# A change to a kernel

A Trainium2 kernel in raw Bass. Each change is traced through the code before it is run; then its result is given, and at the end why.

## The inputs

From the reference program:

~~~python
D_MODEL = 1024
BATCH = 1
SEQ = 1024
DEPTH = 1
DEC_BATCH = 8
DEC_SEQ = 16
PAST_LEN = 256
CHUNK = 64
MIX_W = D_MODEL // 2
HEAD_DIM = 64
LRU_BLOCKS = MIX_W // HEAD_DIM
LRU_BD = MIX_W // LRU_BLOCKS
LRU_CONV = 4
LRU_C = 8.0
SWA_HEADS = MIX_W // HEAD_DIM
SWA_KV = max(1, SWA_HEADS // 4)
WINDOW = 128
WINDOW_CHUNKS = WINDOW // CHUNK
RWKV_HEADS = MIX_W // HEAD_DIM
RWKV_HD = HEAD_DIM
W_LORA = 64
A_LORA = 64
G_LORA = 128
RWKV_COLS = 3 * MIX_W + W_LORA + A_LORA + G_LORA
RWKV_SPLITS = [MIX_W, 2 * MIX_W, 3 * MIX_W, 3 * MIX_W + W_LORA, 3 * MIX_W + W_LORA + A_LORA]
N_BRANCH = 3
SWA_COLS = (SWA_HEADS + 2 * SWA_KV) * HEAD_DIM
IN_COLS = 2 * MIX_W + SWA_COLS + RWKV_COLS + N_BRANCH * D_MODEL
IN_SPLITS = [MIX_W, 2 * MIX_W, 2 * MIX_W + SWA_COLS, 2 * MIX_W + SWA_COLS + RWKV_COLS]
N_MEM = 256
X_HEADS = 4
X_HD = D_MODEL // X_HEADS
D_FF = 11 * D_MODEL // 4
FFN_CONV = 3
RMS_EPS = 1e-6
GN_EPS = 64e-5
NEG = -1e30
~~~

## The kernel

This version passes the check below. Parts that the changes do not touch are left out, as marked.

~~~python
from contextlib import ExitStack
import numpy as np
import concourse.bass as bass
from concourse import mybir
F32 = mybir.dt.float32
F32R = mybir.dt.float32r
ALU = mybir.AluOpType
ACT = mybir.ActivationFunctionType
AX = mybir.AxisListType
P = 128
D = 1024
KD = D // P
SEQ = 1024
NB, NS = 8, 16
T = SEQ + NB * NS
TC = 384
NTC = T // TC
TT = T // P
MIX = 512
KM = MIX // P
NH, HD = 8, 64
CH = 64
NCH = SEQ // CH
FF = 2816
KF = FF // P
NMEM = 256
XH, XHD = 4, 256
# ... lines 28 to 69 left out
    def sb(self, name, shape, dt=F32):
        return self.ctx.enter_context(self.nc.sbuf_tensor(f"{self.name}_{name}", shape, dt))
    def banks(self, n=8):
# ... lines 73 to 77 left out
class Product:
    def __init__(self, st, tag, kt, pairs, weights, xh, xl, banks, tc=TC, ntc=NTC, bufs=None):
        self.st, self.kt, self.pairs, self.w = st, kt, pairs, weights
        self.xh, self.xl, self.tc, self.ntc = xh, xl, tc, ntc
        self.bank = [banks[:ntc], banks[ntc:2 * ntc]]
        self.raw, self.hi, self.lo = bufs or Product.buffers(st, kt, tag)
# ... lines 84 to 89 left out
    def buffers(st, kt, tag):
        return tuple([st.sb(f"{tag}_{n}{s}", [P, kt, P], dt) for s in range(2)]
                     for n, dt in (("raw", F32), ("hi", F32R), ("lo", F32R)))
# ... lines 93 to 99 left out
    def split_hi(self, act, p, s):
# ... lines 101 to 103 left out
        act.copy(self.hi[s][:, 0:self.kt], self.raw[s][:, 0:self.kt]).then_inc(self.rounded, 1)
    def split_lo(self, dve, p, s):
        dve.wait_ge(self.rounded, p * 2 + (s + 1))
        dve.tensor_tensor(self.lo[s][:, 0:self.kt], self.raw[s][:, 0:self.kt],
# ... lines 108 to 124 left out
    def products(self, pe):
        def tile(p, s, wait):
# ... lines 127 to 129 left out
            passes = ((self.hi, self.xh), (self.lo, self.xh), (self.hi, self.xl))
# ... lines 131 to 143 left out
class Norm:
    def __init__(self, st, tag, xt, gain, xh, xl, ones, banks, tc=TC, ntc=NTC, kd=KD, bufs=None):
        self.xt, self.gain, self.xh, self.xl, self.ones, self.banks = xt, gain, xh, xl, ones, banks
# ... lines 147 to 155 left out
    def scalar(self, act):
# ... lines 157 to 163 left out
        for c in range(self.ntc):
            act.wait_ge(self.summed, self.kd * (c + 1))
            act.activation(self.rs[:, self.cols(c)], self.banks[c][:, 0:self.tc], ACT.Sqrt,
                           scale=1.0 / D, bias=self.eps[:, 0:1]).then_inc(self.rooted, 1)
        if self.xh is not None:
            for i in range(self.ntc * self.kd):
                c, k = divmod(i, self.kd)
                act.wait_ge(self.normed, i + 1)
                act.copy(self.xh[:, k, self.cols(c)], self.xn[:, i % 2, 0:self.tc]).then_inc(self.rounded, 1)
# ... lines 173 to 205 left out
def stage_in_projection(nc, env, io):
    with Stage(nc, "inproj") as st:
        banks = st.banks()
# ... lines 209 to 219 left out
        with nc.Block() as block:
# ... lines 221 to 232 left out
            def _(act):
# ... lines 234 to 237 left out
                def evac(p, s):
                    if not (isinstance(p, int) and p == 0):
                        act.wait_ge(stored[s], p * 16)
                    for c in range(NTC):
                        act.wait_ge(prod.ready, (p * 2 + s) * NTC + (c + 1))
                        act.copy(out[s][:, c * TC:(c + 1) * TC], prod.bank[s][c][:, 0:TC]).then_inc(prod.used, 1)
# ... lines 244 to 259 left out
def stage_lru(nc, env, io):
    with Stage(nc, "lru") as st:
        banks = st.banks()
# ... lines 263 to 269 left out
        S = st.sem
# ... lines 271 to 275 left out
        with nc.Block() as block:
# ... lines 277 to 304 left out
            def _(act):
# ... lines 306 to 308 left out
                act.activation(sp[:, 1], sp[:, 0], ACT.Exp, scale=-1.0).then_inc(S("e"), 1)
# ... lines 310 to 320 left out
                for ct in range(KM):
                    act.activation(a[:, ct], r[:, ct], ACT.Exp, scale=sp[:, 6, ct:ct + 1]).then_inc(S("a"), 1)
                    act.activation(m[:, ct], r[:, ct], ACT.Tanh, scale=sp[:, 5, ct:ct + 1]).then_inc(S("tanh"), 1)
# ... lines 324 to 391 left out
def stage_swa(nc, env, io):
    with Stage(nc, "swa") as st:
        banks = st.banks()
        q = st.sb("q", [P, 2, T // CH, 2, CH])
# ... lines 396 to 405 stand in the diff
        vc = st.sb("v_sample", [NK, NB, P])
        qm = st.sb("q_masked", [P, 4, NB, P])
        ss = st.sb("scores_sample", [P, NH, NK + 1])
        sst = st.sb("stat_sample", [P, 3, NH])
        pts = st.sb("probs_t_sample", [NK, NH, P])
        S = st.sem
        ident = env["mask"]("ident")
        SC = HD ** -0.5
        zt = io["z"]
        units = [(g, b) for g in range(2) for b in range(2)]
        with nc.Block() as block:
            @block.sync
            def _(eng):
                for ct in range(4):
                    eng.dma_start(q[:, ct // 2, :, ct % 2], zt[Z_Q + ct].rearrange("p (c t) -> p c t", t=CH)).then_inc(S("qkv_in"), 16)
# ... lines 421 to 431 left out
                eng.wait_ge(S("attended"), NCH)
                eng.wait_ge(S("sample_out"), 2)
                eng.dma_start(io["branch"][1], ob[:]).then_inc(S("stored"), 16)
                eng.wait_ge(S("stored"), 16 * 4)
            @block.gpsimd
            def _(pool):
                pool.memset(qm[:], 0.0).then_inc(S("q_zero"), 1)
                pool.wait_ge(S("q_zero"), 1)
                pool.wait_ge(S("qkv_in"), 16 * 9)
                for b in range(NB):
                    at = b * NS % CH
                    pool.tensor_copy(qm[:, :, b, b * NS:(b + 1) * NS].rearrange("p (g n) t -> p g n t", g=2),
                                     q[:, :, NCH + b * NS // CH, :, at:at + NS]).then_inc(S("q_masked"), 1)
                for n in range(2):
                    pool.tensor_copy(kc[:, n, :, 0:NS], k2[:, n, SEQ:T].rearrange("p (b s) -> p b s", b=NB)).then_inc(S("k_new"), 1)
# ... lines 447 to 454 stand in the diff
                    for g, b in units:
                        kk = k2[64 * b:64 * b + 64, 0 if b == g else 1, lo:lo + nk]
                        qq = q[64 * b:64 * b + 64, g, c].rearrange("p n t -> p (n t)")
                        mm = pe.matmul(bs[b][:, g * P:g * P + nk], qq, kk, start=True, stop=True, skip_group_check=True)
                    mm.then_inc(S("scores"), 1)
# ... lines 460 to 479 stand in the diff
                for h in range(NH):
                    g, b = h // 4, h % 2
                    for s in range(NB):
                        mm = pe.matmul(banks[6 + b][:, (h // 2) * NK:(h // 2 + 1) * NK], qm[64 * b:64 * b + 64, h // 2, s, :],
                                       kc[64 * b:64 * b + 64, 0 if b == g else 1, s, :], start=(s == 0), stop=(s == NB - 1),
                                       skip_group_check=True)
                mm.then_inc(S("scores_sample"), 1)
                pe.wait_ge(S("v_turned_copied"), NCH)
                for s in range(NB):
                    if s:
                        pe.wait_ge(S("v_sample_copied"), s)
                    pe.transpose(banks[2][0:NS, 0:P], v[:, SEQ + s * NS:SEQ + (s + 1) * NS], ident).then_inc(S("v_sample_turned"), 1)
                pe.wait_ge(S("probs_sample"), 1)
                for n in range(2):
                    pe.wait_ge(S("probs_t_sample") if n else S("probs_t"), n or NCH)
                    for h in range(4 * n, 4 * n + 4):
                        mm = pe.transpose(banks[3][0:NK, (h % 4) * P:(h % 4 + 1) * P], ss[:, h, 0:NK], ident)
# ... lines 497 to 499 left out
                pe.wait_ge(S("attended"), NCH)
                for g in range(2):
                    for b in range(2):
                        for s in range(NB):
                            mm = pe.matmul(banks[4 + g][64 * b:64 * b + 64, s * 2 * NS:(s + 1) * 2 * NS], vc[:, s, g * HD:(g + 1) * HD],
                                           pts[:, 4 * g + b:4 * g + b + 3:2, s * NS:(s + 1) * NS],
                                           start=True, stop=True, skip_group_check=True)
# ... lines 507 to 525 stand in the diff
                    act.copy(vc[0:NS, s, :], banks[2][0:NS, 0:P]).then_inc(S("v_sample_copied"), 1)
                act.wait_ge(S("centred_sample"), 1)
                act.activation(ss[:], ss[:], ACT.Exp).then_inc(S("exp_sample"), 1)
                for n in range(2):
                    act.wait_ge(S("probs_turned_sample"), n + 1)
                    act.copy(pts[:, 4 * n:4 * n + 4], banks[3][0:NK, :].rearrange("p (n t) -> p n t", n=4)).then_inc(S("probs_t_sample"), 1)
            @block.vector
            def _(dve):
# ... lines 534 to 536 left out
                    ins.then_inc(S("dve_step"), 1)
                    dve.wait_ge(S("dve_step"), steps[0])
                dve.wait_ge(S("qkv_in"), 16 * 9)
                for n, (g, b) in enumerate(units):
# ... lines 541 to 552 stand in the diff
                    dve.tensor_copy(x[:, :, P], sinkq[:]).then_inc(S("sink_put"), 1)
                    dve.wait_ge(S("scored"), 2 * c + 2)
                    dve.wait_ge(S("sink_put"), c + 1)
                    link(dve.tensor_reduce(z[:, 0], x[:, :, 0:nk], AX.X, ALU.max))
                    link(dve.tensor_tensor(z[:, 0], z[:, 0], sinkq[:], ALU.max))
                    m = z[:, 0].rearrange("p (n o) -> p n o", o=1)
# ... lines 559 to 578 stand in the diff
                link(dve.tensor_copy(ss[:, :, NK], sink[:]))
                link(dve.tensor_reduce(sst[:, 0], ss[:], AX.X, ALU.max))
                up = lambda x, n: x.rearrange("p (n o) -> p n o", o=1).broadcast_to([P, NH, n])
                dve.tensor_tensor(ss[:], ss[:], up(sst[:, 0], NK + 1), ALU.subtract).then_inc(S("centred_sample"), 1)
# ... lines 583 to 587 left out
                for g in range(2):
                    dve.tensor_copy(ob[:, 2 * g:2 * g + 2, SEQ:T].rearrange("p n (s t) -> p s n t", s=NB),
                                    banks[4 + g][:, 0:NB * 2 * NS].rearrange("p (s n t) -> p s n t", s=NB, n=2)).then_inc(S("sample_out"), 1)
def stage_rwkv(nc, env, io):
    with Stage(nc, "rwkv") as st:
        banks = st.banks()
# ... lines 594 to 612 left out
        MrbT, MrkT, TiT = ([two(f"{n}{i}", t4) for i in range(2)] for n in ("MrbT", "MrkT", "TT"))
# ... lines 614 to 620 left out
        S0bd, S0c = st.sb("state0_diag", [P, NB, KM, P]), st.sb("state0", [P, KM, NB, HD])
        X0T = Zm[0]
        Um = S0bd[:].rearrange("p b k v -> p b (k v)")
        S = st.sem
        mask, vec = env["mask"], env["vec"]
        ident, head = mask("ident"), mask("head")
# ... lines 627 to 633 left out
        heads = [(p, s, slice((2 * p + s) * HD, (2 * p + s + 1) * HD), slice(p * P, (p + 1) * P)) for p in range(KM) for s in range(2)]
        LAST = TT - 1
# ... lines 636 to 638 left out
        ROUNDS = range(-1, TT + 2)
        is_tile = lambda i: 0 <= i < TT
        def levels(t):
            return [n for n in (4, 8, 16, 32, 64) if n <= (CH if t < LAST else NS)] if is_tile(t) else []
        merges = [sum(len(levels(u)) for u in range(t)) for t in range(TT + 1)]
        written = lambda t: sum(4 * len(levels(u)) + 2 for u in range(t))
        with nc.Block() as block:
            @block.sync
            def _(eng):
                def load_z(u):
                    lo = u * P
                    first = 1 if u in (0, LAST) else 0
                    eng.dma_start(z[u % 2][:, :, first:P + 1], zt[Z_RW:Z_G, :, lo - 1 + first:lo + P].rearrange("n p t -> p n t")).then_inc(S(f"z_in{u % 2}"), 16)
# ... lines 652 to 677 left out
                eng.wait_ge(S("state"), NCH)
# ... lines 679 to 682 left out
                for slot in range(2):
                    eng.wait_ge(S(f"out_stored{slot}"), 16 * ((TT + 1 - slot) // 2))
            @block.gpsimd
            def _(pool):
# ... lines 687 to 732 left out
                for r in range(-1, TT + 3):
# ... lines 734 to 760 left out
                    if u < LAST:
                        pool.wait_ge(S("P"), 3 * u + 2)
                        pool.tensor_copy(pend[u % 3][:], Pp[:, :, CH - 1:P:CH]).then_inc(S("pend"), 1)
# ... lines 764 to 772 left out
            def _(act):
                def lora_inputs(u):
# ... lines 775 to 779 left out
                    act.copy(wl[64:128, :], zs(u)[64:128, 12, :]).then_inc(S("lora_in"), 1)
                def copy_u(b, c):
                    act.wait_ge(S("U"), 2 * b + c + 1)
                    act.copy(U[rows(c), :], banks[0][rows(c), :]).then_inc(S("U_copied"), 1)
                def copy_z(t, i):
                    for s in range(2):
                        act.wait_ge(S("Z"), 2 * (merges[t] + i) + s + 1)
                        act.copy(flat(Zm[s][:]), banks[2 + s][:]).then_inc(S("Z_copied"), 1)
                def copy_l(t, s):
                    act.wait_ge(S("grams"), 4 * t + 2 * s + 2)
                    act.copy(flat(L[s][:]), banks[2][:]).then_inc(S("L"), 1)
                def copy_tokens(u, n, dst):
# ... lines 792 to 794 left out
                    act.copy(dst[u % 3][:], banks[PREP][:]).then_inc(S("tok_copied"), 1)
                def sides(src, dst, ready, u):
# ... lines 797 to 799 left out
                    for s in range(2):
                        act.copy(dst[s][rows(s)], src[rows(s)]).then_inc(S("sides"), 1)
                def deviation2(n):
                    act.wait_ge(S("centred"), n + 1)
                    act.activation(dev2[:], OT[n % 2][:], ACT.Square).then_inc(S("dev2"), 1)
                def deviation(n):
                    act.wait_ge(S("var"), n + 1)
                    act.activation(flat(dev[:]), banks[1 if n < LAST else 2][:], ACT.Sqrt, scale=1.0 / HD,
                                   bias=env["eps"][:, 1:2]).then_inc(S("dev"), 1)
                act.wait_ge(S("zeros"), 6)
                for r in ROUNDS:
# ... lines 811 to 825 left out
                    if b == LAST:
                        act.wait_ge(S("X0T"), 1)
                        act.copy(flat(X0T[:]), banks[3][:]).then_inc(S("X0T_copied"), 1)
                        act.wait_ge(S("U"), NCH + 1)
                        act.copy(U[:], banks[6][:]).then_inc(S("U_copied"), 1)
# ... lines 831 to 841 left out
                    if prep:
# ... lines 843 to 845 left out
                        act.copy(GO[u % 4][:], bank4(PREP)).then_inc(S("g"), 1)
# ... lines 847 to 851 left out
                        act.activation(Pi[:], c_[:], ACT.Exp, scale=DEC).then_inc(S("P"), 1)
                        act.activation(Pp[:], c_[:], ACT.Exp, scale=-DEC).then_inc(S("P"), 1)
                        act.activation(Pv[:], cprev[:], ACT.Exp, scale=-DEC).then_inc(S("P"), 1)
# ... lines 855 to 870 left out
                    if is_tile(b):
# ... lines 872 to 874 left out
                        act.copy(OT[b % 2][:], bank4(7)).then_inc(S("o"), 1)
                    if norm:
                        act.wait_ge(S("normed"), n + 1)
                        for ct in range(KM):
                            o = OT[n % 2][:, ct]
                            act.activation(o, o, ACT.Identity, scale=vb1("rwkv_ln_w", ct), bias=vb1("rwkv_ln_b", ct)).then_inc(S("affine"), 1)
            @block.vector
            def _(dve):
# ... lines 883 to 906 left out
                def masked(t, s):
# ... lines 908 to 918 left out
                    tt(TiT[q][s][:], TiT[q][s][:], mb("ident"), ALU.add).then_inc(S("T"), 1)
                    dve.wait_ge(S("L"), 2 * t + s + 1)
                    link(tt(Ti[s][:], L[s][:], mb("off2"), ALU.mult))
                    tt(Ti[s][:], Ti[s][:], mb("ident"), ALU.add).then_inc(S("T"), 1)
# ... lines 923 to 926 left out
                for r in ROUNDS:
# ... lines 928 to 937 left out
                    if norm:
                        o = OT[n % 2]
                        dve.wait_ge(S("mean"), n + 1)
                        stt(out=flat(o[:]), in0=banks[0 if n < LAST else 3][:], scalar=-1.0 / HD, in1=flat(o[:]),
                            op0=ALU.mult, op1=ALU.add).then_inc(S("centred"), 1)
# ... lines 943 to 950 left out
                    if b == LAST:
                        dve.wait_ge(S("X"), NCH + 1)
                        tt(X[:], banks[4][:], Z1[b % 2][:], ALU.add).then_inc(S("X_added"), 1)
                        dve.wait_ge(S("U_copied"), NCH + 1)
                        for part, src in enumerate((U, Vt[b % 3])):
                            if part:
                                dve.wait_ge(S("S_update"), NCH + 1)
                            for s in range(NB):
                                dve.tensor_scalar(Um[:, s, :], src[:], env["sample_rows"][:, s:s + 1], None, ALU.mult).then_inc(S("row_masked"), 1)
                        dve.wait_ge(S("S_update"), NCH + 2)
# ... lines 961 to 1026 left out
            def _(pe):
# ... lines 1028 to 1043 left out
                def from_state(b, c):
# ... lines 1045 to 1051 left out
                    if b and c == 0:
                        pe.wait_ge(S("centred"), b)
# ... lines 1054 to 1113 left out
                def samples():
# ... lines 1115 to 1117 left out
                    pe.wait_ge(S("Z1_copied"), TT)
                    pe.wait_ge(S("T"), written(TT))
                    for p in range(KM):
                        for i in range(NB):
                            bc = slice(i * NS, (i + 1) * NS)
                            pc = slice(p * P + i * NS, p * P + (i + 1) * NS)
                            first = p == 0 and i == 0
# ... lines 1125 to 1128 left out
                    for p in range(KM):
                        mm = pe.transpose(banks[4][:, p * P:(p + 1) * P], X0T[:, p, :], ident)
                    mm.then_inc(S("X"), 1)
                    pe.wait_ge(S("X_added"), NCH + 1)
# ... lines 1133 to 1135 left out
                    pe.wait_ge(S("U_copied"), NCH + 1)
                    outputs(LAST)
                    pe.wait_ge(S("centred"), LAST)
# ... lines 1139 to 1235 left out
class StreamSplit:
# ... lines 1237 to 1246 left out
    def scalar(self, act):
        for k in range(self.n):
            act.wait_ge(self.arrived[k % self.SLOTS], 16 * (k // self.SLOTS + 1))
            act.copy(self.xh[:, k], self.ring[:, k % self.SLOTS]).then_inc(self.rounded, 1)
# ... lines 1251 to 1261 left out
def stage_merge(nc, env, io):
    with Stage(nc, "merge") as st:
        banks = st.banks()
        S = st.sem
# ... lines 1266 to 1275 left out
        with nc.Block() as block:
# ... lines 1277 to 1317 left out
            def _(dve):
                for n in range(3):
                    splits[n].vector(dve)
                    prod = prods[n]
                    def evac(p, s):
# ... lines 1323 to 1325 left out
                        elif n == 2:
# ... lines 1327 to 1352 left out
        banks = st.banks()
        S = st.sem
# ... lines 1355 to 1396 left out
def stage_queries(nc, env, io):
    with Stage(nc, "xq") as st:
        banks = st.banks()
        S = st.sem
        xt, vec = env["xt"], env["vec"]
        xh, xl = st.sb("xh", [P, KD, T], F32R), st.sb("xl", [P, KD, T], F32R)
        mem = st.sb("mem", [P, KD, NMEM])
# ... lines 1404 to 1407 left out
        nm = Norm(st, "nm", mem, vec[:, VAT["norm_mem"]:], xh, xl, ones, banks, tc=NMEM, ntc=1, bufs=nbufs)
        nx.eps = nm.eps = env["eps"]
        pq = Product(st, "wq", KD, KD // 2, wtile(io["w_xq"], KD), xh, xl, banks, bufs=bufs)
        pm = Product(st, "wm", KD, KD, wtile(io["w_mem_kv"], KD), xh, xl, banks[6:8], tc=NMEM, ntc=1, bufs=bufs)
        kv = env["kv"]
        with nc.Block() as block:
# ... lines 1414 to 1420 left out
            def _(act):
# ... lines 1422 to 1426 left out
                def evac(p, s):
                    if not (isinstance(p, int) and p == 0):
                        act.wait_ge(S(f"q_stored{s}"), p * 16)
                    for c in range(NTC):
                        act.wait_ge(pq.ready, (p * 2 + s) * NTC + (c + 1))
                        act.copy(out[s][:, c * TC:(c + 1) * TC], pq.bank[s][c][:, 0:TC]).then_inc(pq.used, 1)
# ... lines 1433 to 1440 left out
            def _(dve):
                nm.vector(dve)
                def evac(p, s):
                    dve.wait_ge(pm.ready, p * 2 + (s + 1))
                    dve.tensor_copy(kv[:, bass.ds(p * 2 + s, 1)].rearrange("p o t -> p (o t)"), pm.bank[s][0][:, 0:NMEM]).then_inc(pm.used, 1)
# ... lines 1446 to 1457 left out
def stage_cross(nc, env, io):
    with Stage(nc, "cross") as st:
        banks = st.banks()
        S = st.sem
# ... lines 1462 to 1468 stand in the diff
        qm = st.sb("q_masked", [P, KD, 2, P])
        ks = [st.sb(f"k_sample{i}", [P, KD, NMEM]) for i in range(2)]
        vs = [st.sb(f"v_sample{i}", [P, 2, D]) for i in range(2)]
        SC = XHD ** -0.5
        NT = TT - 1
        b2 = lambda i: banks[i][:].rearrange("p (h m) -> p h m", h=2)
        dt_ = lambda i: banks[i][:].rearrange("p (n t) -> p n t", n=4)
        with nc.Block() as block:
            @block.sync
            def _(sp):
                sp.dma_start(q[:], io["q"]).then_inc(S("q_in"), 16)
                for b in range(NB):
                    if b >= 2:
                        sp.wait_ge(S("k_used"), b - 1)
                    sp.dma_start(ks[b % 2][:], io["mem_k"][b]).then_inc(S(f"k_in{b % 2}"), 16)
# ... lines 1484 to 1488 left out
            def _(pool):
                pool.wait_ge(S("q_in"), 16)
                for b in range(NB):
                    if b >= 2:
                        pool.wait_ge(S("k_used"), b - 1)
                    pool.memset(qm[:, :, b % 2], 0.0).then_inc(S("q_zero"), 1)
                    pool.wait_ge(S("q_zero"), b + 1)
                    pool.tensor_copy(qm[:, :, b % 2, b * NS:(b + 1) * NS], q[:, :, SEQ + b * NS:SEQ + (b + 1) * NS]).then_inc(S("q_masked"), 1)
            def softmax_scores(pe, t, keys):
                if t:
                    pe.wait_ge(S("scored"), 2 * t)
                for h in range(XH):
                    for d in range(2):
                        mm = pe.matmul(banks[h // 2][:, (h % 2) * NMEM:(h % 2 + 1) * NMEM], q[:, 2 * h + d, t * P:(t + 1) * P],
                                       keys(h, d), start=(d == 0), stop=(d == 1), skip_group_check=True)
                mm.then_inc(S("scores"), 1)
            def turn_probs(pe, t):
                pe.wait_ge(S("probs"), t + 1)
                if t:
                    pe.wait_ge(S("probs_t"), 2 * t)
# ... lines 1509 to 1521 stand in the diff
                    for j in range(4):
                        m, f = n // 2, (n % 2) * 4 + j
                        mm = pe.transpose(banks[6 + n % 2][:, j * P:(j + 1) * P], kv[:, KD + f, m * P:(m + 1) * P], ident)
# ... lines 1525 to 1554 stand in the diff
                    for f in range(KD):
                        for m in range(2):
                            mm = pe.matmul(banks[4 + f // 4][:, (f % 4) * P + b * NS:(f % 4) * P + (b + 1) * NS],
                                           vs[b % 2][:, m, f * P:(f + 1) * P], pt[:, f // 2, m, b * NS:(b + 1) * NS],
                                           start=(m == 0), stop=(m == 1), skip_group_check=True)
                    mm.then_inc(S("v_used"), 1)
                pe.matmul(banks[7][:, 0:2], ident, ident[:, 0:2], start=True, stop=True).then_inc(S("weighted"), 1)
            @block.scalar
            def _(act):
                for n in range(4):
# ... lines 1565 to 1579 stand in the diff
                    act.dma_start(io["xo"][:, :, t * P:(t + 1) * P], o[t % 2][:]).then_inc(S(f"out_stored{t % 2}"), 16)
                act.wait_ge(S("out_stored0"), 16 * 5)
                act.wait_ge(S("out_stored1"), 16 * 4)
            @block.vector
            def _(dve):
                steps = [0]
                def link(ins):
                    steps[0] += 1
# ... lines 1588 to 1598 stand in the diff
                    for n in range(2):
                        m = z[:, 0, 2 * n:2 * n + 2].rearrange("p (h o) -> p h o", o=1).broadcast_to([P, 2, NMEM])
# ... lines 1601 to 1610 stand in the diff
        S = st.sem
        xt, vec = env["xt"], env["vec"]
        xh, xl = st.sb("xh", [P, KD, T], F32R), st.sb("xl", [P, KD, T], F32R)
        PAD = 2 + SEQ + NB * (2 + NS)
# ... lines 1615 to 1626 left out
        with nc.Block() as block:
# ... lines 1628 to 1662 left out
            def _(act):
                norm.scalar(act)
                def evac(p, s):
# ... lines 1666 to 1668 left out
                    for c in range(NTC):
                        act.wait_ge(prod.ready, (p * 2 + s) * NTC + (c + 1))
                        n = TC if c < NTC - 1 else SEQ - c * TC
                        f = act.copy(u[s][:, 2 + c * TC:2 + c * TC + n], prod.bank[s][c][:, 0:n]).then_inc(S(f"u{s}"), 1)
                    act.copy(padded(u[s])[:, :, 2:], prod.bank[s][NTC - 1][:, TC - NB * NS:TC].rearrange("p (b s) -> p b s", b=NB)).then_inc(S(f"u{s}"), 1)
# ... lines 1674 to 1716 left out
        banks = st.banks()
        S = st.sem
# ... lines 1719 to 1738 left out
OUTS = {"y": [P, KD, T], "o_conv_p": [KM, P, 3], "o_conv_s": [KM, P, NB, 3], "o_h": [P, KM, NB + 1],
        "o_swa_new": [2, P, P + NB * NS], "o_swa_kept": [2 * NB, (P - NS) * P], "o_shift": [P, NRW, NB + 1], "o_state_p": [P, KM, P], "o_state_s": [P, KM, NB, HD],
        "o_mem": [P, 2 * KD, NMEM], "o_ffn": [P, 2 * KF, 2 * (NB + 1)]}
SCRATCH = {"z": [Z_N, P, T], "branch": [3, P, KM, T], "merged": [P, KD, T], "q": [P, KD, T], "xo": [P, KD, T], "h": [P, KF, T]}
def hybrid_stream_step(nc, io, stages=99):
    for name, shape in SCRATCH.items():
        io[name] = nc.dram_tensor(f"scratch_{name}", shape, F32, kind="Internal").ap() if name not in io else io[name]
    with ExitStack() as ctx:
        sb = lambda n, s: ctx.enter_context(nc.sbuf_tensor(n, s, F32))
# ... lines 1748 to 1760 left out
        with nc.sbuf_tensor("mem_kv", [P, 2 * KD, NMEM], F32) as kv:
# ... lines 1762 to 1768 left out
def lay_out(i):
# ... lines 1770 to 1773 left out
    a = {"xt": feat(np.concatenate([i["x_prompt"].reshape(SEQ, D), i["x_sample"].reshape(NB * NS, D)])),
         "memt": feat(i["mem_prompt"].reshape(NMEM, D)), "masks": shape_masks()}
# ... lines 1776 to 1788 left out
    k = one["cache_swa_k"][:, CH:]
    two = [k.transpose(2, 3, 0, 1).reshape(P, NB, CH), k[:, :, ::-1].transpose(2, 3, 0, 1).reshape(P, NB, CH)]
    a["swa_k"] = c(np.stack(two, axis=1))
    a["swa_v"] = c(one["cache_swa_v"][:, CH:].transpose(1, 0, 2, 3).reshape(CH, NB, P))
# ... lines 1793 to 1797 left out
    s0 = one["state_rwkv"].reshape(NB, KM, 2, HD, HD).transpose(2, 4, 1, 0, 3)
    a["s0"] = c(s0.reshape(P, KM, NB, HD))
    diag = np.zeros((2, HD, NB, KM, 2, HD), np.float32)
# ... lines 1801 to 1803 left out
    a["mem_k"] = c(one["cache_mem_k"].reshape(NB, NMEM, KD, P).transpose(0, 3, 2, 1))
# ... lines 1805 to 1807 left out
def hand_back(o):
# ... lines 1809 to 1813 left out
    new = o["o_swa_new"].transpose(0, 2, 1).reshape(2, P + NB * NS, 2, HD)
    swa_p = [c(n[:P].reshape(1, 1, P, 2, HD)) for n in new]
    kept = o["o_swa_kept"].reshape(2, 1, NB, P - NS, 2, HD)
    swa_s = [np.concatenate([old, n[P:].reshape(1, NB, NS, 2, HD)], axis=2) for old, n in zip(kept, new)]
    shift = o["o_shift"].transpose(2, 1, 0).reshape(NB + 1, 1, NRW * P)
    sp = o["o_state_p"].reshape(2, HD, KM, 2, HD)
    s_p = np.stack([sp[s, :, :, s] for s in range(2)]).transpose(2, 0, 3, 1).reshape(1, 1, NH, HD, HD)
    s_s = o["o_state_s"].reshape(2, HD, KM, NB, HD).transpose(3, 2, 0, 4, 1).reshape(1, NB, NH, HD, HD)
    ffn = o["o_ffn"].transpose(2, 1, 0).reshape(NB + 1, 2, 2 * FF)
    mem = o["o_mem"].transpose(2, 1, 0).reshape(NMEM, 2, XH, XHD)
# ... lines 1824 to 1837 left out
~~~

## The check

Each version is built for the chip and then run in the instruction-level simulator with its race detector on. The run must end, and the outputs must be finite and agree with the reference within bounds. A version can fail by a data race, a semaphore race, a deadlock, NaN or inf, wrong values, a read of memory that it has not written, or a refusal by the build. The simulator fills memory that was never written with NaN and refuses most reads of bytes that still belong to an earlier tile.

## Change 1, to the kernel above

~~~diff
--- before.py
+++ after.py
@@ -396,10 +396,10 @@
         k2 = st.sb("k", [P, 2, T])
         v = st.sb("v", [P, T])
         sink, sinkq = st.sb("sink", [P, NH]), st.sb("sink_of_row", [P, 4])
-        s_ = [st.sb(f"scores{i}", [P, 4, P + 1]) for i in range(2)]
+        s_ = [st.sb(f"scores{i}", [P, 4, P + 1]) for i in range(3)]
         stat = [st.sb(f"stat{i}", [P, 3, 4]) for i in range(2)]
         pt = [st.sb(f"probs_t{i}", [P, 4, P]) for i in range(2)]
-        vt = [st.sb(f"v_t{i}", [P, P]) for i in range(2)]
+        vt = [st.sb(f"v_t{i}", [P, P]) for i in range(3)]
         ob = st.sb("out", [P, 4, T])
         NK = NS + CH
         kc = st.sb("k_sample", [P, 2, NB, NK])
@@ -447,8 +447,10 @@
             @block.tensor
             def _(pe):
                 pe.wait_ge(S("qkv_in"), 16 * 9)
-                for c in range(NCH):
-                    lo, nk = max(c - 1, 0) * CH, CH * min(c + 1, 2)
+                def keys_of(c):
+                    return max(c - 1, 0) * CH, CH * min(c + 1, 2)
+                def scores(c):
+                    lo, nk = keys_of(c)
                     bs = banks[0:2]
                     if c:
                         pe.wait_ge(S("scored"), 2 * c)
@@ -460,20 +462,30 @@
                     if c >= 1:
                         pe.wait_ge(S("v_turned_copied"), c)
                     pe.transpose(banks[2][0:nk, 0:P], v[:, lo:lo + nk], ident).then_inc(S("v_turned"), 1)
+                def turn_probs(c):
+                    nk = keys_of(c)[1]
                     pe.wait_ge(S("probs"), c + 1)
                     if c:
                         pe.wait_ge(S("probs_t"), c)
                     for n in range(4):
-                        mm = pe.transpose(banks[3][0:nk, n * P:(n + 1) * P], s_[c % 2][:, n, 0:nk], ident)
+                        mm = pe.transpose(banks[3][0:nk, n * P:(n + 1) * P], s_[c % 3][:, n, 0:nk], ident)
                     mm.then_inc(S("probs_turned"), 1)
+                def weigh(c):
+                    nk = keys_of(c)[1]
                     pe.wait_ge(S("probs_t"), c + 1)
                     pe.wait_ge(S("v_turned_copied"), c + 1)
                     if c:
                         pe.wait_ge(S("attended"), c)
                     for n, (g, b) in enumerate(units):
-                        mm = pe.matmul(banks[4 + g][64 * b:64 * b + 64, 0:P], vt[c % 2][0:nk, g * HD:(g + 1) * HD],
+                        mm = pe.matmul(banks[4 + g][64 * b:64 * b + 64, 0:P], vt[c % 3][0:nk, g * HD:(g + 1) * HD],
                                        pt[c % 2][0:nk, n, :], start=True, stop=True, skip_group_check=True)
                     mm.then_inc(S("weighted"), 1)
+                for i in range(NCH + 2):
+                    if i < NCH:
+                        scores(i)
+                    if i >= 2:
+                        turn_probs(i - 2)
+                        weigh(i - 2)
                 pe.wait_ge(S("q_masked"), NB)
                 pe.wait_ge(S("k_new"), 2)
                 pe.wait_ge(S("cache_in"), 32)
@@ -507,19 +519,27 @@
                 mm.then_inc(S("weighted_sample"), 1)
             @block.scalar
             def _(act):
-                for c in range(NCH):
-                    nk = CH * min(c + 1, 2)
-                    act.wait_ge(S("centred"), c + 1)
-                    n = nk if c == 0 else P + 1
-                    act.activation(s_[c % 2][:, :, 0:n], s_[c % 2][:, :, 0:n], ACT.Exp).then_inc(S("exp"), 1)
-                    if c == 0:
-                        act.activation(s_[0][:, :, P:P + 1], s_[0][:, :, P:P + 1], ACT.Exp).then_inc(S("exp_sink0"), 1)
-                    act.wait_ge(S("v_turned"), c + 1)
-                    if c >= 2:
-                        act.wait_ge(S("weighted"), c - 1)
-                    act.copy(vt[c % 2][0:nk, :], banks[2][0:nk, 0:P]).then_inc(S("v_turned_copied"), 1)
-                    act.wait_ge(S("probs_turned"), c + 1)
-                    act.copy(pt[c % 2][0:nk], banks[3][0:nk, :].rearrange("p (n t) -> p n t", n=4)).then_inc(S("probs_t"), 1)
+                for i in range(NCH + 2):
+                    if i < NCH:
+                        nk = CH * min(i + 1, 2)
+                        act.wait_ge(S("v_turned"), i + 1)
+                        if i >= 3:
+                            act.wait_ge(S("weighted"), i - 2)
+                        act.copy(vt[i % 3][0:nk, :], banks[2][0:nk, 0:P]).then_inc(S("v_turned_copied"), 1)
+                    if i >= 2:
+                        c = i - 2
+                        nk = CH * min(c + 1, 2)
+                        act.wait_ge(S("probs_turned"), c + 1)
+                        if c >= 2:
+                            act.wait_ge(S("weighted"), c - 1)
+                        act.copy(pt[c % 2][0:nk], banks[3][0:nk, :].rearrange("p (n t) -> p n t", n=4)).then_inc(S("probs_t"), 1)
+                    if i < NCH:
+                        nk = CH * min(i + 1, 2)
+                        act.wait_ge(S("centred"), i + 1)
+                        n = nk if i == 0 else P + 1
+                        act.activation(s_[i % 3][:, :, 0:n], s_[i % 3][:, :, 0:n], ACT.Exp).then_inc(S("exp"), 1)
+                        if i == 0:
+                            act.activation(s_[0][:, :, P:P + 1], s_[0][:, :, P:P + 1], ACT.Exp).then_inc(S("exp_sink0"), 1)
                 act.wait_ge(S("cache_in"), 32)
                 for s in range(NB):
                     act.wait_ge(S("v_sample_turned"), s + 1)
@@ -541,12 +561,12 @@
                     for half in range(2):
                         h = 4 * g + 2 * half + b
                         link(dve.tensor_copy(sinkq[64 * half:64 * half + 64, n:n + 1], sink[64 * half:64 * half + 64, h:h + 1]))
-                for c in range(NCH):
+                def centre(c):
                     nk = CH * min(c + 1, 2)
-                    x, z = s_[c % 2], stat[c % 2]
+                    x, z = s_[c % 3], stat[c % 2]
                     dve.wait_ge(S("scores"), c + 1)
-                    if c >= 2:
-                        dve.wait_ge(S("probs_turned"), c - 1)
+                    if c >= 3:
+                        dve.wait_ge(S("probs_turned"), c - 2)
                     for b in range(2):
                         dve.tensor_scalar(x[:, b::2, 0:nk], banks[b][:, 0:2 * P].rearrange("p (g k) -> p g k", g=2)[:, :, 0:nk],
                                           SC, None, ALU.mult).then_inc(S("scored"), 1)
@@ -559,20 +579,31 @@
                     if c == 0:
                         link(dve.tensor_tensor(x[:, :, P:P + 1], x[:, :, P:P + 1], m, ALU.subtract))
                         dve.tensor_tensor(x[:, :, 0:nk], x[:, :, 0:nk], m.broadcast_to([P, 4, nk]), ALU.subtract).then_inc(S("centred"), 1)
-                        dve.wait_ge(S("exp_sink0"), 1)
                     else:
                         dve.tensor_tensor(x[:], x[:], m.broadcast_to([P, 4, P + 1]), ALU.subtract).then_inc(S("centred"), 1)
+                def normalise(c):
+                    nk = CH * min(c + 1, 2)
+                    x, z = s_[c % 3], stat[c % 2]
+                    if c == 0:
+                        dve.wait_ge(S("exp_sink0"), 1)
                     dve.wait_ge(S("exp"), c + 1)
                     link(dve.tensor_reduce(z[:, 1], x[:, :, 0:nk], AX.X, ALU.add))
                     link(dve.tensor_tensor(z[:, 1], z[:, 1], x[:, :, P], ALU.add))
                     link(dve.reciprocal(z[:, 2], z[:, 1]))
                     dve.tensor_tensor(x[:, :, 0:nk], x[:, :, 0:nk], z[:, 2].rearrange("p (n o) -> p n o", o=1).broadcast_to([P, 4, nk]),
                                       ALU.mult).then_inc(S("probs"), 1)
-                    dve.wait_ge(S("weighted"), c + 1)
-                    for g in range(2):
-                        o = dve.tensor_copy(ob[:, 2 * g:2 * g + 2, c * CH:(c + 1) * CH],
-                                            banks[4 + g][:, 0:P].rearrange("p (n t) -> p n t", n=2))
-                    o.then_inc(S("attended"), 1)
+                for i in range(NCH + 3):
+                    if i < NCH:
+                        centre(i)
+                    if 1 <= i <= NCH:
+                        normalise(i - 1)
+                    if i >= 3:
+                        c = i - 3
+                        dve.wait_ge(S("weighted"), c + 1)
+                        for g in range(2):
+                            o = dve.tensor_copy(ob[:, 2 * g:2 * g + 2, c * CH:(c + 1) * CH],
+                                                banks[4 + g][:, 0:P].rearrange("p (n t) -> p n t", n=2))
+                        o.then_inc(S("attended"), 1)
                 dve.wait_ge(S("scores_sample"), 1)
                 for b in range(2):
                     link(dve.tensor_scalar(ss[:, b::2, 0:NK], banks[6 + b][:, 0:4 * NK].rearrange("p (n k) -> p n k", n=4), SC, None, ALU.mult))
@@ -1462,7 +1493,7 @@
         kv, ident = env["kv"], env["mask"]("ident")
         q = st.sb("q", [P, KD, T])
         v = st.sb("v", [P, 2, D])
-        s_ = [st.sb(f"scores{i}", [P, XH, NMEM]) for i in range(2)]
+        s_ = [st.sb(f"scores{i}", [P, XH, NMEM]) for i in range(3)]
         stat = [st.sb(f"stat{i}", [P, 3, XH]) for i in range(2)]
         pt = st.sb("probs_t", [P, XH, 2, P])
         o = [st.sb(f"out{i}", [P, KD, P]) for i in range(2)]
@@ -1509,13 +1540,27 @@
                 for h in range(XH):
                     for m in range(2):
                         mm = pe.transpose(banks[2 + h // 2][:, ((h % 2) * 2 + m) * P:((h % 2) * 2 + m + 1) * P],
-                                          s_[t % 2][:, h, m * P:(m + 1) * P], ident)
+                                          s_[t % 3][:, h, m * P:(m + 1) * P], ident)
                 mm.then_inc(S("probs_turned"), 1)
                 pe.wait_ge(S("probs_t"), 2 * (t + 1))
                 if t:
                     pe.wait_ge(S("out_copied"), 2 * t)
             @block.tensor
             def _(pe):
+                def sample_scores():
+                    pe.wait_ge(S("scored"), 2 * NT)
+                    for b in range(NB):
+                        pe.wait_ge(S("q_masked"), b + 1)
+                        pe.wait_ge(S(f"k_in{b % 2}"), 16 * (b // 2 + 1))
+                        for h in range(XH):
+                            for d in range(2):
+                                first = b == 0 and d == 0
+                                mm = pe.matmul(banks[h // 2][:, (h % 2) * NMEM:(h % 2 + 1) * NMEM], qm[:, 2 * h + d, b % 2, :],
+                                               ks[b % 2][:, 2 * h + d, :], start=(first and h % 2 == 0), stop=(b == NB - 1 and d == 1),
+                                               skip_group_check=True)
+                        mm.then_inc(S("k_used"), 1)
+                    mm_scores = pe.matmul(banks[7][:, 0:2], ident, ident[:, 0:2], start=True, stop=True)
+                    mm_scores.then_inc(S("scores"), 1)
                 for n in range(4):
                     if n >= 2:
                         pe.wait_ge(S("v_copied"), n - 1)
@@ -1525,30 +1570,19 @@
                     mm.then_inc(S("v_turned"), 1)
                 pe.wait_ge(S("v_copied"), 4)
                 pe.wait_ge(S("q_in"), 16)
-                for t in range(NT + 1):
+                for t in range(NT + 2):
                     if t < NT:
                         softmax_scores(pe, t, lambda h, d: kv[:, 2 * h + d, :])
-                    if t == 0:
+                    elif t == NT:
+                        sample_scores()
+                    if t < 2:
                         continue
-                    turn_probs(pe, t - 1)
+                    turn_probs(pe, t - 2)
                     for f in range(KD):
                         for m in range(2):
                             mm = pe.matmul(banks[4 + f // 4][:, (f % 4) * P:(f % 4 + 1) * P], v[:, m, f * P:(f + 1) * P],
                                            pt[:, f // 2, m, :], start=(m == 0), stop=(m == 1), skip_group_check=True)
                     mm.then_inc(S("weighted"), 1)
-                pe.wait_ge(S("scored"), 2 * NT)
-                for b in range(NB):
-                    pe.wait_ge(S("q_masked"), b + 1)
-                    pe.wait_ge(S(f"k_in{b % 2}"), 16 * (b // 2 + 1))
-                    for h in range(XH):
-                        for d in range(2):
-                            first = b == 0 and d == 0
-                            mm = pe.matmul(banks[h // 2][:, (h % 2) * NMEM:(h % 2 + 1) * NMEM], qm[:, 2 * h + d, b % 2, :],
-                                           ks[b % 2][:, 2 * h + d, :], start=(first and h % 2 == 0), stop=(b == NB - 1 and d == 1),
-                                           skip_group_check=True)
-                    mm.then_inc(S("k_used"), 1)
-                mm_scores = pe.matmul(banks[7][:, 0:2], ident, ident[:, 0:2], start=True, stop=True)
-                mm_scores.then_inc(S("scores"), 1)
                 turn_probs(pe, NT)
                 for b in range(NB):
                     pe.wait_ge(S(f"v_in{b % 2}"), 16 * (b // 2 + 1))
@@ -1565,15 +1599,22 @@
                     m, f = n // 2, (n % 2) * 512
                     act.wait_ge(S("v_turned"), n + 1)
                     act.copy(v[:, m, f:f + 512], banks[6 + n % 2][:]).then_inc(S("v_copied"), 1)
-                for t in range(TT):
-                    act.wait_ge(S("centred"), t + 1)
-                    act.activation(s_[t % 2][:], s_[t % 2][:], ACT.Exp, scale=SC).then_inc(S("exp"), 1)
+                def exponentials(i):
+                    act.wait_ge(S("centred"), i + 1)
+                    act.activation(s_[i % 3][:], s_[i % 3][:], ACT.Exp, scale=SC).then_inc(S("exp"), 1)
+                for i in range(TT + 2):
+                    if i < 2:
+                        exponentials(i)
+                        continue
+                    t = i - 2
                     act.wait_ge(S("probs_turned"), t + 1)
                     for n in range(2):
                         act.copy(pt[:, 2 * n:2 * n + 2].rearrange("p h m t -> p (h m t)"), banks[2 + n][:]).then_inc(S("probs_t"), 1)
-                    act.wait_ge(S("weighted"), t + 1)
                     if t >= 2:
                         act.wait_ge(S(f"out_stored{t % 2}"), 16 * (t // 2))
+                    if i < TT:
+                        exponentials(i)
+                    act.wait_ge(S("weighted"), t + 1)
                     for n in range(2):
                         act.copy(o[t % 2][:, 4 * n:4 * n + 4], dt_(4 + n)).then_inc(S("out_copied"), 1)
                     act.wait_ge(S("out_copied"), 2 * t + 2)
@@ -1588,11 +1629,11 @@
                     ins.then_inc(S("dve_step"), 1)
                     dve.wait_ge(S("dve_step"), steps[0])
                 up = lambda x: x.rearrange("p (h o) -> p h o", o=1).broadcast_to([P, XH, NMEM])
-                for t in range(TT):
-                    x, z = s_[t % 2], stat[t % 2]
+                def centre(t):
+                    x, z = s_[t % 3], stat[t % 2]
                     dve.wait_ge(S("scores"), t + 1)
-                    if t >= 2:
-                        dve.wait_ge(S("probs_turned"), t - 1)
+                    if t >= 3:
+                        dve.wait_ge(S("probs_turned"), t - 2)
                     for n in range(2):
                         dve.tensor_reduce(z[:, 0, 2 * n:2 * n + 2], b2(n), AX.X, ALU.max).then_inc(S("maxed"), 1)
                     dve.wait_ge(S("maxed"), 2 * t + 2)
@@ -1601,10 +1642,17 @@
                         dve.tensor_tensor(x[:, 2 * n:2 * n + 2], b2(n), m, ALU.subtract).then_inc(S("scored"), 1)
                     dve.wait_ge(S("scored"), 2 * t + 2)
                     dve.tensor_copy(z[:, 1], z[:, 0]).then_inc(S("centred"), 1)
+                def normalise(t):
+                    x, z = s_[t % 3], stat[t % 2]
                     dve.wait_ge(S("exp"), t + 1)
                     link(dve.tensor_reduce(z[:, 1], x[:], AX.X, ALU.add))
                     link(dve.reciprocal(z[:, 2], z[:, 1]))
                     dve.tensor_tensor(x[:], x[:], up(z[:, 2]), ALU.mult).then_inc(S("probs"), 1)
+                for t in range(TT + 1):
+                    if t < TT:
+                        centre(t)
+                    if t:
+                        normalise(t - 1)
 def stage_up(nc, env, io):
     with Stage(nc, "up") as st:
         banks = st.banks()
~~~

### Trace

1. Hunks in order.
   - SWA buffers: `s_` and `vt` go from two to three slots. `stat` and `pt` stay at two.
   - SWA PE: the chunk loop becomes `scores(i)`, then `turn_probs(i-2)` and `weigh(i-2)`, over 18 trips. Banks 0-5 are touched.
   - SWA ACT: each trip copies `vt[i%3]`, copies `pt` for i-2, then runs Exp for i.
   - SWA DVE: `centre(i)`, `normalise(i-1)`, evacuation of i-3, over 19 trips.
   - Cross buffers: `s_` gets three slots.
   - Cross PE: two tiles ahead, with `sample_scores()` moved to t=8, ahead of `turn_probs(6)`.
   - Cross ACT: `exponentials` runs two ahead, and the `out_stored` wait moves above it.
   - Cross DVE: `centre(t)`, then `normalise(t-1)`.

2. Space. SWA grows by 4·129·4 = 2064 B plus 512 B. Cross grows by 4·256·4 = 4096 B. The printed cross tensors come to about 108 KiB, with `kv` at 16 KiB and `xt` (taken as [P, 8, 1152]) at 36 KiB. That is about 160 KiB against roughly 208 KiB usable. The masks and vectors are unprinted, but the growth is small.

3. SWA first trips: can the queues block each other?
   - PE runs scores(0), then scores(1) after `scored`>=2, then scores(2) after `scored`>=4. Its v transposes need `v_turned_copied`>=1 and >=2.
   - ACT i=0 copies `vt[0]`, then waits `centred`>=1 and raises `exp`. i=1 does the same.
   - DVE i=0 centres 0. i=1 centres 1 and normalises 0, giving `probs`=1.
   - PE turn(0) passes. ACT i=2 needs `v_turned`>=3, issued before turn(0), then `probs_turned`>=1, and gives `probs_t`=1. weigh(0) follows.

4. SWA middle trip, i=7.
   - PE scores(7) needs `scored`>=14, from centre(6) on DVE trip 6. Its transpose needs `v_turned_copied`>=7, from ACT trip 6.
   - turn(5) needs `probs`>=6, from normalise(5) on DVE trip 6, which needs `exp`>=6 from ACT trip 5.
   - weigh(5) needs `probs_t`>=6, from ACT trip 7 before its Exp. It also needs `attended`>=5, meaning chunk 4 evacuated on DVE trip 7. That trip first runs centre(7), needing `scores`>=8, already issued at the head of PE trip 7, and `probs_turned`>=5. It then runs normalise(6), needing `exp`>=7 from ACT trip 6. Finally `weighted`>=5 comes from PE trip 6. No wait points forward to something behind it.

5. SWA tail. PE trips 16 and 17 turn and weigh chunks 14 and 15. ACT trips 16 and 17 copy `pt` for 14 and 15. DVE i=16 runs normalise(15) and evacuates 13; i=17 and 18 evacuate 14 and 15. `attended` ends at 16 = NCH and `probs_t` at 16, the values that the sample part waits for.

6. Is each reused SWA slot free?
   - `s_[c%3]`: centre(3) overwrites slot 0 after `probs_turned`>=1, so turn(0) has read it. In general `c - 2` names turn(c-3), which is the right reader.
   - `vt[i%3]`: i=3 waits `weighted`>=1, so weigh(0) is finished with slot 0.
   - `pt[c%2]`: c=2 waits `weighted`>=1. The old loop had this wait above the `vt` copy; the new `act.wait_ge(S("weighted"), c - 1)` restores it for `pt`.

7. `stat` has only two slots while centre runs ahead. Does centre(c+1) hit what normalise(c) reads? It uses the other parity. centre(c+2) comes after normalise(c) and writes only row 0. Row 2, read by the final multiply of normalise(c), is rewritten in normalise(c+2). That function waits `exp`>=c+3; ACT issued that Exp after `probs_turned`>=c+1, and turn(c) waited `probs`>=c+1. For the last pair, 13 and 15, this chain still holds: the Exp of chunk 15 follows `probs_turned`>=14.

8. SWA PSUM. Banks 0/1 are guarded by `scored`, bank 2 by `v_turned_copied`, bank 3 by `probs_t` (turn(c) waits c) and banks 4/5 by `attended`. The Trainium skill says that engines on one bank and quadrant must be kept apart by a semaphore; each of these counts names the last reader of the bank. The sample transposes reuse banks 2 and 3 after `v_turned_copied`>=16 and `probs_t`>=16.

9. Unwritten bytes. Chunk 0 fills only 64 key columns and the sink column of slot 0. Its Exp covers `0:64` and column P separately, and turn(0) reads `0:64`. `exp_sink0` is waited in normalise(0) before column P is read. Slots 1 and 2 first serve chunks of 128 keys, so the Exp over `P + 1` columns sees written bytes. `vt[0]` is read only to `nk`=64 rows by weigh(0), and the same holds for `pt[0]`.

10. Cross start. PE issues scores 0, 1, 2, then turn(0). DVE trip 1 gives `probs`=1. ACT i=2 copies `pt`, reaching `probs_t`=2, then runs `exponentials(2)`, which waits `centred`>=3; that needs only `scores`>=3, already issued. Then it waits `weighted`>=1, which PE can reach because `probs_t`=2 preceded the Exp.

11. `pt` is single in cross: is it overwritten early? ACT at i=3 writes `pt` after finishing i=2, which waited `weighted`>=1. So the previous weighting has read it. Banks 4/5 remain guarded by `out_copied`>=2t inside `turn_probs`.

12. Cross slots. centre(3) waits `probs_turned`>=1, matching turn(0). Row 1 of `stat` is written by the `tensor_copy` in centre(t+2), after normalise(t) has passed its linked reciprocal. Centre's own copy is ordered before the reduce into row 1 through `centred` and `exp`. `exponentials(8)` follows `probs_turned`>=7, so multiply(6) precedes reciprocal(8) as well.

13. Moved `sample_scores()` at t=8. It waits `scored`>=16, so centre(7) has read banks 0/1. Its masks and keys depend on `k_used`, raised inside the same loop. The dummy matmul raises `scores` to 9 into bank 7, last read before `v_copied`>=4. turn(6) then needs `probs`>=7, from DVE trip 7. centre(8) needs `scores`>=9 and `probs_turned`>=6, both earlier on PE. ACT i=8 needs `probs_turned`>=7, copies `pt`, then waits `centred`>=9: available.

14. Does the earlier sample work starve a load? The value loads lie in omitted lines. The printed key-load loop waits only on `k_used`, and no printed line makes it depend on the moved weighting.

15. Cross end. PE t=9 turns and weighs 7, after normalise(7) on DVE trip 8. DVE trip 9 runs normalise(8) after `exp`>=9, and turn(8) follows. ACT i=10 handles t=8 with the dummy's `weighted`=9. At that point `out_stored0` waits 64, its four earlier stores; the moved wait depends only on stores already issued. The final counts 16·5 and 16·4 match nine tiles, with one store per semaphore outstanding at a time.

16. Operands keep their engines, memories and dtypes. Helpers close over names defined before their calls. `t % 3` is applied in PE, ACT and DVE alike, as is `c % 3`.

17. Weighing. No step left a fault. The riskiest new access is ACT's `pt[c % 2]` write in SWA, now detached from the `vt` wait and closed by the new `weighted` wait of c-1. Next is `exponentials(8)` ahead of `weighted`, closed by `sample_scores()` preceding turn(6). The forecast is that the version passes, with residual doubt for the omitted lines.

Verdict before the run: it passes the check (chance of passing: 92 in 100).

### Result

The version passed the check.

## Why change 1 passed

A near version deadlocked:

~~~text
DeadlockException: Deadlock detected!
simulate(): machine quiescent with 20 timeline(s) still parked — deadlock:
  core 0 I-10649: parked on SemWait { wait: SyncWait { sync_type: semaphore, id: 103, ant_name: Some("cross_k_used"), wait_mode: sem_ge_imm, wait_value: Some(1), wait_reg: None }, receive_overhead_ns: 0 }
  core 0 I-10684: parked on SemWait { wait: SyncWait { sync_type: semaphore, id: 103, ant_name: Some("cross_k_used"), wait_mode: sem_ge_imm, wait_value: Some(1), wait_reg: None }, receive_overhead_ns: 35 }
[cut]
~~~

From that version to this one (the hunks that bear on the fault; 3 others are left out):

~~~diff
--- before.py
+++ after.py
@@ -1548,4 +1548,18 @@
             @block.tensor
             def _(pe):
+                def sample_scores():
+                    pe.wait_ge(S("scored"), 2 * NT)
+                    for b in range(NB):
+                        pe.wait_ge(S("q_masked"), b + 1)
+                        pe.wait_ge(S(f"k_in{b % 2}"), 16 * (b // 2 + 1))
+                        for h in range(XH):
+                            for d in range(2):
+                                first = b == 0 and d == 0
+                                mm = pe.matmul(banks[h // 2][:, (h % 2) * NMEM:(h % 2 + 1) * NMEM], qm[:, 2 * h + d, b % 2, :],
+                                               ks[b % 2][:, 2 * h + d, :], start=(first and h % 2 == 0), stop=(b == NB - 1 and d == 1),
+                                               skip_group_check=True)
+                        mm.then_inc(S("k_used"), 1)
+                    mm_scores = pe.matmul(banks[7][:, 0:2], ident, ident[:, 0:2], start=True, stop=True)
+                    mm_scores.then_inc(S("scores"), 1)
                 for n in range(4):
                     if n >= 2:
@@ -1557,10 +1571,12 @@
                 pe.wait_ge(S("v_copied"), 4)
                 pe.wait_ge(S("q_in"), 16)
-                for t in range(NT + 1):
+                for t in range(NT + 2):
                     if t < NT:
                         softmax_scores(pe, t, lambda h, d: kv[:, 2 * h + d, :])
-                    if t == 0:
+                    elif t == NT:
+                        sample_scores()
+                    if t < 2:
                         continue
-                    turn_probs(pe, t - 1)
+                    turn_probs(pe, t - 2)
                     for f in range(KD):
                         for m in range(2):
@@ -1568,17 +1584,4 @@
                                            pt[:, f // 2, m, :], start=(m == 0), stop=(m == 1), skip_group_check=True)
                     mm.then_inc(S("weighted"), 1)
-                pe.wait_ge(S("scored"), 2 * NT)
-                for b in range(NB):
-                    pe.wait_ge(S("q_masked"), b + 1)
-                    pe.wait_ge(S(f"k_in{b % 2}"), 16 * (b // 2 + 1))
-                    for h in range(XH):
-                        for d in range(2):
-                            first = b == 0 and d == 0
-                            mm = pe.matmul(banks[h // 2][:, (h % 2) * NMEM:(h % 2 + 1) * NMEM], qm[:, 2 * h + d, b % 2, :],
-                                           ks[b % 2][:, 2 * h + d, :], start=(first and h % 2 == 0), stop=(b == NB - 1 and d == 1),
-                                           skip_group_check=True)
-                    mm.then_inc(S("k_used"), 1)
-                mm_scores = pe.matmul(banks[7][:, 0:2], ident, ident[:, 0:2], start=True, stop=True)
-                mm_scores.then_inc(S("scores"), 1)
                 turn_probs(pe, NT)
                 for b in range(NB):
@@ -1597,17 +1600,20 @@
                     act.wait_ge(S("v_turned"), n + 1)
                     act.copy(v[:, m, f:f + 512], banks[6 + n % 2][:]).then_inc(S("v_copied"), 1)
-                for i in range(TT + 1):
-                    if i < TT:
-                        act.wait_ge(S("centred"), i + 1)
-                        act.activation(s_[i % 2][:], s_[i % 2][:], ACT.Exp, scale=SC).then_inc(S("exp"), 1)
-                    if i == 0:
+                def exponentials(i):
+                    act.wait_ge(S("centred"), i + 1)
+                    act.activation(s_[i % 3][:], s_[i % 3][:], ACT.Exp, scale=SC).then_inc(S("exp"), 1)
+                for i in range(TT + 2):
+                    if i < 2:
+                        exponentials(i)
                         continue
-                    t = i - 1
+                    t = i - 2
                     act.wait_ge(S("probs_turned"), t + 1)
                     for n in range(2):
                         act.copy(pt[:, 2 * n:2 * n + 2].rearrange("p h m t -> p (h m t)"), banks[2 + n][:]).then_inc(S("probs_t"), 1)
-                    act.wait_ge(S("weighted"), t + 1)
                     if t >= 2:
                         act.wait_ge(S(f"out_stored{t % 2}"), 16 * (t // 2))
+                    if i < TT:
+                        exponentials(i)
+                    act.wait_ge(S("weighted"), t + 1)
                     for n in range(2):
                         act.copy(o[t % 2][:, 4 * n:4 * n + 4], dt_(4 + n)).then_inc(S("out_copied"), 1)
@@ -1625,8 +1631,8 @@
                 up = lambda x: x.rearrange("p (h o) -> p h o", o=1).broadcast_to([P, XH, NMEM])
                 def centre(t):
-                    x, z = s_[t % 2], stat[t % 2]
+                    x, z = s_[t % 3], stat[t % 2]
                     dve.wait_ge(S("scores"), t + 1)
-                    if t >= 2:
-                        dve.wait_ge(S("probs_turned"), t - 1)
+                    if t >= 3:
+                        dve.wait_ge(S("probs_turned"), t - 2)
                     for n in range(2):
                         dve.tensor_reduce(z[:, 0, 2 * n:2 * n + 2], b2(n), AX.X, ALU.max).then_inc(S("maxed"), 1)
~~~

The riskiest spot is the tail of the cross stage. The ninth tile's scores come from `sample_scores()`, not `softmax_scores`. DVE runs `centre(t)` before `normalise(t - 1)`, so on trip 8 `centre(8)` waits for `scores` >= 9 before `normalise(7)` can raise `probs` to 8.

In the near version PE ran the sample scores after a loop whose last trip called `turn_probs(pe, 7)`. That call waits for `probs` >= 8. PE waited for DVE, and DVE waited for the ninth `scores`, which stood behind PE's wait. ACT gave no way out: its trip 8 waited for `centred` >= 9 before copying tile 7's probabilities. No sample matmul raised `cross_k_used`. The two printed parked waits for value 1 are likely the SP and Pool queues at b = 2, victims of the cycle; the message does not print the PE and DVE waits.

Here `elif t == NT: sample_scores()` issues the ninth scores before `turn_probs(pe, t - 2)` for tile 6, hence before tile 7. Its wait, `scored` >= 16, is met by `centre(7)`. `centre(8)` also needs `probs_turned` >= 6, raised on PE trip 7. ACT trip 8 copies tile 6's `pt` before `exponentials(8)`. The deciding rule comes from the code: a queue stops at an unmet wait, and these waits now form no cycle.

The trace in hindsight. The forecast was right. Step 13 decided it: it takes the moved call at t=8, finds `scored` >= 16, `scores` 9, `probs` >= 7 and `centred` >= 9 all reachable, and step 17 names `sample_scores()` preceding turn(6) as the closing line. Recounted, those values hold, as do 108 KiB for the cross tensors, 2064 B plus 512 B of SWA growth and nine `weighted` increments. Step 14 rested on left-out value loads, and step 2 on an assumed shape for `xt` and unprinted tensors. The pass settles both doubts for the simulator; no chip run is shown.

To carry over. When a pipelined loop runs one tile ahead and its last tile is produced by separate code after the loop, check that this producer is issued before any consumer step whose partner engine first waits for that last tile.
